# A change to a kernel

A Trainium2 kernel in Tile. Each change is traced through the code before it is run; then its result is given, and at the end why.

## The inputs

From the reference program:

~~~python
D_MODEL = 1024
BATCH = 1
SEQ = 256
DEPTH = 2
PLE_DIM = 256
N_EVEN = (DEPTH + 1) // 2
N_ODD = DEPTH // 2
DA_HEADS = 4
DA_HEAD_DIM = 64
DA_V_DIM = 2 * DA_HEAD_DIM
DA_QK_WIDTH = DA_HEADS * 2 * DA_HEAD_DIM
DA_WIDTH = DA_HEADS * DA_V_DIM
ROPE_THETA = 500000.0
ROT_DIM = DA_HEAD_DIM // 4
Q_BLOCK = 128
SC_WIDTH = 512
SC_WIDTH_CONV = 3
EVEN_IN_WIDTH = 3 * DA_QK_WIDTH // 2 * 2 // 2 * 0 + DA_QK_WIDTH * 2 + DA_WIDTH + 3 * SC_WIDTH
GM_WIDTH = D_MODEL
GM_GROUPS = 8
GM_GROUP_CH = GM_WIDTH // GM_GROUPS
GM_CHUNK = 128
D_FF = 2816
N_EXPERTS = 8
TOP_K = 2
MOE_BLOCK = 256
RMS_EPS = 1e-6
LN_EPS = 1e-5
HEAD_DIM = 64
D_MIX = D_MODEL
N_MIXERS = 4
N_GROUP_HEADS = D_MIX // (N_MIXERS * HEAD_DIM)
QB = 128
NEG = -1e30
TINY = 1e-30
BIG = 1e9
SWA_HEADS = N_GROUP_HEADS
SWA_KV_HEADS = 2
SWA_WINDOW = 128
MLA_HEADS = N_GROUP_HEADS
MLA_Q_RANK = 3 * D_MODEL // 16
MLA_KV_RANK = D_MODEL // 8
MLA_NOPE = 64
MLA_ROPE = 32
MLA_V = 64
ROPE_THETA_2 = 10000.0
NSA_CMP_LEN = 32
def setup_inputs(seed=0):
    out = dict(first_inputs(seed))
    for name, value in second_inputs(seed + 1).items():
        if name != "x":
            out[name + "_2"] = value
    return out
def setup_inputs(seed=0):
    import zlib
    import numpy as np
    out = dict(_drawn_inputs(seed))
    spreads = {}
    factors = {'ln_ple': 3.44,
     'c_ln_b': 4.944,
     'norm_mix_g_2': 8.0,
     'norm_mlp_g_2': 4.542,
     'b_ada_2': 2.674,
     'swa_sinks_2': 28.112,
     'mla_q_norm_g_2': 8.0,
     'mla_kv_norm_g_2': 8.0,
     'nsa_cmp_pos_k_2': 8.0,
     'nsa_cmp_pos_v_2': 31.15,
     'nsa_cmp_k_w1_2': 4.334,
     'nsa_cmp_k_w2_2': 4.198,
     'final_norm_g_2': 8.293}
    for name, (base, spread) in spreads.items():
        noise = np.random.default_rng([zlib.crc32(name.encode()), seed]).standard_normal(out[name].shape)
        drawn = base * np.exp(spread * noise) if base else spread * noise
        out[name] = jnp.asarray(drawn.astype(out[name].dtype))
    for name, factor in factors.items():
        out[name] = (out[name] * factor).astype(out[name].dtype)
    return out
~~~

## The kernel

This version passes the check below. Parts that the changes do not touch are left out, as marked.

~~~python
import contextlib
import math
import concourse.bass as bass
import concourse.tile as tile
from concourse import mybir
F32 = mybir.dt.float32
F32R = mybir.dt.float32r
BF = mybir.dt.bfloat16
I32 = mybir.dt.int32
U32 = mybir.dt.uint32
AF = mybir.ActivationFunctionType
OP = mybir.AluOpType
AX = mybir.AxisListType
# ... lines 14 to 16 left out
KD = 8
# ... lines 18 to 39 left out
class Prog:
    def __init__(self, tc, a, st, look=2, raw=3, dbg=None):
        self.tc, self.nc, self.a, self.st = tc, tc.nc, a, st
# ... lines 43 to 46 left out
        self.adas = iter(())
    def pool(self, name, bufs=1, **k):
        return self.st.enter_context(self.tc.tile_pool(name=name, bufs=bufs, **k))
    def big(self, name, shape, dt=F32):
        return self.p8.tile(shape, dt, tag="B8", name=name)
    def psum(self, tag, name, shape=(128, 512), dt=F32):
        if tag not in self.banks:
            tag = "ac"
        pool = self.pm if tag in ("mm", "st") else self.pp
        return pool.tile(list(shape), dt, tag=tag, name=name, bufs=self.banks[tag])
    def mm(self, name, shape=(128, 512), dt=F32):
        return self.psum("mm", name, shape, dt)
    def ac(self, name, shape=(128, 512), dt=F32):
        return self.psum("ac", name, shape, dt)
# ... lines 61 to 63 left out
    def add(self, gen, name=""):
        if name:
            self.live.add(name)
            def named():
                yield from gen
# ... lines 69 to 93 left out
    def plan(self):
        a = self.a
        ch = []
        def cols(key, w, c0, n=256):
            ch.append((key, [128, KD, n], [(slice(0, n), w[:, c0:c0 + n].rearrange("(k p) n -> p k n", p=128))]))
        def pack(key, w, parts):
            o, segs = 0, []
            for c0, n in parts:
                segs.append((slice(o, o + n), w[:, c0:c0 + n].rearrange("(k p) n -> p k n", p=128)))
                o += n
            ch.append((key, [128, KD, o], segs))
        def rows(key, w, r0, n=256):
            ch.append((key, [128, n // 128, w.shape[1]],
                       [(slice(0, w.shape[1]), w[r0:r0 + n, :].rearrange("(k p) n -> p k n", p=128))]))
# ... lines 108 to 114 left out
        for f in range(12):
# ... lines 116 to 118 left out
            if f > 0:
                rows(("f2", f - 1), a["ffn_w2"][0], 256 * (f - 1))
        rows(("pple", 0), a["ple_proj"][0], 0)
# ... lines 122 to 128 left out
        for n in range(len(steps) + 1):
            if n < len(steps):
                e, f = steps[n]
                for nm, w in (("m1", a["moe_w1"][0, e]), ("m3", a["moe_w3"][0, e])):
                    if f < 5:
                        for h in range(2):
                            ch.append(((nm, e, f, h), [128, 4, 512],
                                       [(slice(0, 512), w[512 * h:512 * h + 512, 512 * f:512 * f + 512]
# ... lines 137 to 139 left out
            if n:
                e, f = steps[n - 1]
                for h in range(2 if f < 5 else 1):
                    rows(("m2", e, f, h), a["moe_w2"][0, e], 512 * f + 256 * h)
        rows(("pple", 1), a["ple_proj"][1], 0)
        for i in range(4):
            cols(("gple", 1, i), a["ple_gate"][1], 256 * i)
        for l in range(2):
# ... lines 148 to 159 left out
            for f in range(17):
                if f < 16:
                    cols(("up", l, f), a["w_up_2"][l], 256 * f)
                if f > 0:
                    rows(("dn", l, f - 1), a["w_down_2"][l], 256 * (f - 1))
# ... lines 165 to 167 left out
    def _load(self):
# ... lines 169 to 171 left out
        for i in range(2):
            t = self.p_raw.tile([128, n, shape[2]], F32, tag="raw", name=f"raw{self.i_load}{i}")
            for sl, src in segs:
                self.nc.sync.dma_start(t[:, :, sl], src[:, n * i:n * i + n])
# ... lines 176 to 178 left out
    def _split(self):
# ... lines 180 to 182 left out
        for raw in self.raws.pop(i):
            hi = self.p_hi.tile(raw.shape, F32R, tag="hi", name=f"hi{i}")
            lo = self.p_lo.tile(raw.shape, F32R, tag="lo", name=f"lo{i}")
            nc.scalar.activation(hi, raw, AF.Copy)
# ... lines 187 to 208 left out
    def hilo(self, hi, lo, src):
        self.nc.scalar.activation(hi, src, AF.Copy)
        self.nc.vector.tensor_sub(lo, src, hi.bitcast(F32))
# ... lines 212 to 224 left out
    def mmT(self, ps, w, x, j, nk=KD, start=True, m=128):
# ... lines 226 to 234 left out
    def mmX(self, ps, x, w, tb, c0=0, nc_=256):
# ... lines 236 to 239 left out
        t = slice(128 * tb, 128 * tb + 128)
        for k in range(KD):
            for p, q in ((xhi, whi), (xhi, wlo), (xlo, whi)):
                nc.tensor.matmul(ps, p[:, k, t], q[:, k, c0:c0 + nc_], start=n == 0, stop=n == 3 * KD - 1,
                                 skip_group_check=True)
                n += 1
    def xt(self, name, n=T):
        return self.p_x.tile([128, KD, n], F32R, tag="X", name=name)
    def begin_x(self, g, sh=None, g2=None):
# ... lines 249 to 254 left out
        if g2 is not None:
            gg = self.p_s.tile([128, KD], F32, tag="gg", name="gg", bufs=1)
# ... lines 257 to 259 left out
    def prep(self, i):
# ... lines 261 to 269 left out
        for n in range(1 if g2 is None else 2):
            sq = (self.p_ph if n else self.p_s).tile([128, 2, T], F32, tag=f"sq{n}", name="sq", bufs=3)
# ... lines 272 to 289 left out
    def get_r(self):
        nc = self.nc
        ssq = self.psum("st", "ssq", (128, 2, 2))
        for n, sq in enumerate(self.sqs):
            for b in range(2):
                nc.tensor.matmul(ssq[:, n, b:b + 1], sq[:, 128 * b:128 * b + 128], self.ones[:, 0:1],
# ... lines 296 to 311 left out
    def spread(self, rc):
        nc = self.nc
        dg = self.p_s.tile([128, 2, 128], F32, tag="diag", name="diag")
        ps = self.psum("st", "rsp", (128, T))
        for b in range(2):
            nc.vector.tensor_scalar(dg[:, b], self.ident, rc[:, b:b + 1], None, op0=OP.mult)
            nc.tensor.matmul(ps[:, 128 * b:128 * b + 128], self.ones, dg[:, b], start=True, stop=True)
        r = self.p_s.tile([128, T], F32, tag="nr", name="nr", bufs=2)
        nc.scalar.activation(r, ps, AF.Copy)
        return r
    def scaled(self, out, ps):
        self.nc.vector.tensor_mul(out, ps, self.r[:, None, :].to_broadcast([128, 2, T]))
    def finish(self, i, ps, gate=None):
        nc = self.nc
        h = self.hT[:, 2 * i:2 * i + 2]
        if gate is None:
            nc.vector.tensor_add(h, h, ps)
        else:
            for j in range(2):
                nc.vector.scalar_tensor_tensor(h[:, j], ps[:, j], gate[:, 2 * i + j:2 * i + j + 1], h[:, j],
                                               op0=OP.mult, op1=OP.add)
        self.prep(i)
    def outproj(self, keys, x, nxt, gate=None):
        for i in range(4):
            w = self.get(keys[i])
            if i == 0:
                self.begin_x(*nxt)
            ps = self.mm("op", (128, 2, T))
            for j in range(2):
                self.mmT(ps[:, j], w, x, 128 * j)
            self.finish(i, ps, gate)
            self.tick(pump=i < 3)
    def ffn(self, nf, up, dkey, nxt, gate=None):
        acc = [self.ac(f"y{i}", (128, 2, T)) for i in range(4)]
        G = {}
        def down(f):
            whi, wlo = self.get(dkey(f))
            ghi, glo = G.pop(f)
            last = f == nf - 1
            if last:
                self.begin_x(*nxt())
            for dt in range(KD):
                ps = acc[dt // 2][:, dt % 2]
                n = 0
                for k in range(2):
                    for p, q in ((whi, ghi), (whi, glo), (wlo, ghi)):
                        self.nc.tensor.matmul(ps, p[:, k, 128 * dt:128 * dt + 128], q[:, k, :],
                                              start=f == 0 and n == 0 and dt % 2 == 0, stop=last and n == 5,
                                              skip_group_check=True)
                        n += 1
                if last and dt % 2:
# ... lines 363 to 369 stand in the diff
                self.tick(pump=f < nf - 1)
        down(nf - 1)
    def gtiles(self):
        ghi = self.p_ph.tile([128, 2, T], F32R, tag="ghi", name="ghi", bufs=2)
        glo = self.p_ph.tile([128, 2, T], F32R, tag="glo", name="glo", bufs=2)
        return ghi, glo
    def setup(self):
        nc, a = self.nc, self.a
        self.p_c = self.pool("const")
        self.p_raw = self.pool("raw", 2 * self.nraw)
        self.p_hi = self.pool("hi", 2 * self.look + 2)
        self.p_lo = self.pool("lo", 2 * self.look + 2)
        self.p_s = self.pool("small", 2)
        self.p_x = self.pool("x", 4)
        self.pm = self.pool("pm", 1, space=PSUM)
    def setup2(self):
        nc, a, c = self.nc, self.a, self.p_c
        xt = self.big("xt", [128, 2, D])
        for q in range(2):
            nc.sync.dma_start(xt[:, :, 512 * q:512 * q + 512],
                              a["x"][0, :, 512 * q:512 * q + 512].rearrange("(b p) d -> p b d", p=128))
        lm = self.p_ph.tile([16, 128], F32, name="lm")
        src = a["ln_mix"]
        nc.scalar.dma_start(lm, bass.AP(tensor=src.tensor, offset=src.offset, ap=[[128, 16], [1, 128]]))
        self.svo = {"ln_mix": 0}
        self.fill()
        jp = self.p_ph.tile([128, 128], F32, name="jp")
        nc.gpsimd.iota(jp, pattern=[[-1, 128]], base=0, channel_multiplier=1, allow_small_or_imprecise_dtypes=True)
        self.ident = c.tile([128, 128], F32, name="ident")
        nc.vector.tensor_scalar(self.ident, jp, 0.0, None, op0=OP.is_equal)
        self.identr = c.tile([128, 128], F32R, name="identr")
        nc.vector.tensor_scalar(self.identr, jp, 0.0, None, op0=OP.is_equal)
        self.ones = c.tile([128, 128], F32, name="ones")
        nc.vector.memset(self.ones, 1.0)
        self.eps_rms = c.tile([128, 1], F32, name="eps_rms")
        nc.vector.memset(self.eps_rms, RMS_EPS)
        self.eps_ln = c.tile([128, 1], F32, name="eps_ln")
        nc.vector.memset(self.eps_ln, LN_EPS)
        self.hT = c.tile([128, KD, T], F32, name="hT")
        ps = self.ac("lmT", (128, 16))
        nc.tensor.transpose(ps, lm, self.ident[:16, :16])
        self.sv = c.tile([128, 224], F32, name="svT_sb")
        nc.vector.tensor_copy(self.sv[:, 0:16], ps)
        self.begin_x(self.col("ln_mix", 0))
        for i in range(4):
            ps = self.ac("xT", (128, 2, T))
            for j in range(2):
                for b in range(2):
                    nc.tensor.transpose(ps[:, j, 128 * b:128 * b + 128],
                                        xt[:, b, 128 * (2 * i + j):128 * (2 * i + j) + 128], self.ident)
            nc.vector.tensor_copy(self.hT[:, 2 * i:2 * i + 2], ps)
            self.prep(i)
        self.pump()
    def vectors(self):
        nc, a = self.nc, self.a
        sv = self.p_ph.tile([112, 128], F32, name="sv")
        nc.gpsimd.memset(sv, 0.0)
        o = 0
        for nm in ("a_subln", "ln_ffn", "ln_ple", "final_norm", "norm_mix_g_2", "norm_mlp_g_2", "final_norm_g_2",
                   "c_2"):
            src = a[nm]
            n = math.prod(src.shape) // 128
            src = bass.AP(tensor=src.tensor, offset=src.offset, ap=[[128, n], [1, 128]])
            nc.sync.dma_start(sv[o:o + n, :], src)
            self.svo[nm] = 16 + o
            o += n
        for nm in ("mla_q_norm_g_2", "mla_kv_norm_g_2"):
            src = a[nm]
            self.svo[nm] = 16 + o
            for l in range(2):
                for d in range(0, src.shape[1], 128):
                    n = min(128, src.shape[1] - d)
                    nc.sync.dma_start(sv[o:o + 1, 0:n], src[l:l + 1, d:d + n])
                    o += 1
        bv = self.p_ph.tile([96, 128], F32, name="bv")
        src = a["b_ada_2"]
        nc.sync.dma_start(bv, bass.AP(tensor=src.tensor, offset=src.offset, ap=[[128, 96], [1, 128]]))
        ps = self.ac("svT", (128, 208))
        nc.tensor.transpose(ps[:, :112], sv, self.ident[:112, :112])
        nc.tensor.transpose(ps[:, 112:208], bv, self.ident[:96, :96])
        nc.vector.tensor_copy(self.sv[:, 16:224], ps)
        self.bada = self.sv[:, 128:224]
    def tables(self):
        nc, c = self.nc, self.p_c
        dn = c.tile([128, 384], F32, name="dn")
        nc.gpsimd.iota(dn[:, :128], pattern=[[-1, 128]], base=0, channel_multiplier=1,
                       allow_small_or_imprecise_dtypes=True)
        nc.gpsimd.iota(dn[:, 128:], pattern=[[-1, 256]], base=128, channel_multiplier=1,
                       allow_small_or_imprecise_dtypes=True)
        self.dn = dn
        self.mb = c.tile([128, 384], F32, name="mb")
        nc.vector.tensor_scalar(self.mb, dn, 0.0, -BIG, op0=OP.is_lt, op1=OP.mult)
        nc.vector.tensor_sub(dn, dn, self.mb)
    def col(self, nm, l=0, n=8):
        o = self.svo[nm] + l * n
        return self.sv[:, o:o + n]
    def late_consts(self):
        nc, c = self.nc, self.p_c
        self.dsw = c.tile([128, 384], F32, name="dsw")
        nc.vector.tensor_scalar(self.dsw, self.dn, 128.0, BIG, op0=OP.is_ge, op1=OP.mult)
        nc.vector.tensor_add(self.dsw, self.dsw, self.dn)
        self.dcm = c.tile([128, 2, 16], F32, name="dcm")
        nc.gpsimd.iota(self.dcm, pattern=[[128, 2], [-16, 16]], base=-31, channel_multiplier=1,
                       allow_small_or_imprecise_dtypes=True)
        t = c.tile([128, 2, 16], F32, name="dcm_t")
        nc.vector.tensor_scalar(t, self.dcm, 0.0, BIG, op0=OP.is_lt, op1=OP.mult)
        self.cval = c.tile([128, 2], F32, name="cval")
        nc.vector.tensor_scalar(self.cval, self.dcm[:, :, 0], 0.0, None, op0=OP.is_ge)
        nc.vector.tensor_add(self.dcm, self.dcm, t)
        self.sinks = c.tile([128, 8], F32, name="sinks")
        s = self.a["swa_sinks_2"]
        nc.scalar.dma_start(self.sinks, bass.AP(tensor=s.tensor, offset=s.offset, ap=[[0, 128], [1, 8]]))
        pi = c.tile([128, 2], F32, name="posb")
        nc.gpsimd.iota(pi, pattern=[[128, 2]], base=0, channel_multiplier=1, allow_small_or_imprecise_dtypes=True)
        self.ropeB = self.rope_tables(pi, FREQ_B, "B")
    def rope_tables(self, pos, freqs, nm):
        nc, c = self.nc, self.p_c
# ... lines 487 to 500 left out
        for cc in (c1, c2, c3):
            nc.vector.scalar_tensor_tensor(ang, k, -cc, ang, op0=OP.mult, op1=OP.add)
# ... lines 503 to 511 left out
        nc.vector.tensor_mul(cos, cos, cos)
        nc.vector.tensor_scalar(cos, cos, -2.0, 1.0, op0=OP.mult, op1=OP.add)
        return cos, sin
    def rope(self, t1, t2, cos, sin, shape, pool, nm):
        nc = self.nc
        u = [pool.tile(list(shape), F32, tag=f"{nm}{i}", name=f"{nm}{i}") for i in range(4)]
        nc.vector.tensor_mul(u[0], t1, cos)
        nc.vector.tensor_mul(u[1], t2, sin)
        nc.vector.tensor_mul(u[2], t2, cos)
        nc.vector.tensor_mul(u[3], t1, sin)
        nc.vector.tensor_sub(t1, u[0], u[1])
        nc.vector.tensor_add(t2, u[2], u[3])
    def ple_proj(self, l):
        nc, a = self.nc, self.a
        pt, hi, lo = self.pt
        w = self.get(("pple", l))
        ps = self.ac("pT", (128, 2, T))
        for k in range(2):
            for b in range(2):
                nc.tensor.transpose(ps[:, k, 128 * b:128 * b + 128], pt[:, b, 128 * k:128 * k + 128], self.ident)
        self.hilo(hi, lo, ps)
        pp = self.big("pp", [128, KD, T])
        for i in range(4):
            ps = self.ac("pps", (128, 2, T))
            for j in range(2):
                self.mmT(ps[:, j], w, (hi, lo), 128 * (2 * i + j), nk=2)
            self.nc.scalar.activation(pp[:, 2 * i:2 * i + 2], ps, AF.Copy)
        return pp
    def ple(self, l, nxt):
        nc = self.nc
        p = self.p_ph
        pt = p.tile([128, 2, T], F32, name="pt")
        nc.scalar.dma_start(pt, self.a["p"][l, 0].rearrange("(b q) e -> q b e", q=128))
        self.pt = (pt, p.tile([128, 2, T], F32R, name="pThi"), p.tile([128, 2, T], F32R, name="pTlo"))
        pp = self.ple_proj(l)
        x = self.nx[0:2]
        for i in range(4):
            w = self.get(("gple", l, i))
            ps = self.mm("pg", (128, 2, T))
            for j in range(2):
                self.mmT(ps[:, j], w, x, 128 * j)
            if i == 0:
                self.begin_x(*nxt)
            sg = self.p_ph.tile([128, 2, T], F32, tag="sg", name="sg", bufs=2)
            self.scaled(sg, ps)
            nc.scalar.activation(sg, sg, AF.Sigmoid)
            nc.vector.tensor_mul(sg, sg, pp[:, 2 * i:2 * i + 2])
            h = self.hT[:, 2 * i:2 * i + 2]
            nc.vector.tensor_add(h, h, sg)
            self.prep(i)
            self.mods()
# ... lines 563 to 599 stand in the diff
    def da_mixer(self):
        nc, a = self.nc, self.a
        p = self.p_ph
        posi = p.tile([128, 2], I32, name="posi")
        nc.scalar.dma_start(posi, a["positions"].rearrange("o (b p) -> p (o b)", p=128))
        posf = p.tile([128, 2], F32, name="posf")
        lpt = p.tile([128, 4, 64], F32, name="lpt")
        s = a["a_lambda"]
        nc.scalar.dma_start(lpt, bass.AP(tensor=s.tensor, offset=s.offset, ap=[[0, 128], [64, 4], [1, 64]]))
        lpp = p.tile([128, 2, 64], F32, name="lpp")
        lsum = p.tile([128, 2], F32, name="lsum")
        cw = p.tile([128, 4, 3], F32, name="cw")
        nc.scalar.dma_start(cw, a["a_conv_w"][0].rearrange("(c p) w -> p c w", p=128))
        zc = p.tile([128, 4, T + 2], F32, name="zc")
        nc.gpsimd.memset(zc[:, :, 0:2], 0.0)
        qp = self.big("qp", [128, 4, 2, T])
        nc.gpsimd.memset(qp[64:128, :, 0], 0.0)
        nc.gpsimd.memset(qp[0:64, :, 1], 0.0)
        kT = p.tile([128, 4, T], F32, name="kT")
        v = p.tile([128, 2, 512], F32, name="v")
        x = self.nx[0:2]
        qk = self.big("qk", [128, 2, 1024])
        xhi, xlo = self.xt("ahi"), self.xt("alo")
        oA = {}
        for i in range(6):
            w = self.get(("ain", i))
            ps = self.mm("qkv", (128, 2, 256))
            for tb in range(2):
                self.mmX(ps[:, tb], x, w, tb)
            for tb in range(2):
                o = qk[:, tb, 256 * i:256 * i + 256] if i < 4 else v[:, tb, 256 * (i - 4):256 * (i - 3)]
                nc.scalar.activation(o, ps[:, tb], AF.Identity, scale=self.rc[:, tb:tb + 1])
            if i == 0:
                self.da_tables(posi, posf, lpt, lpp, lsum)
            if i == 1:
                self.vectors()
            if i == 3:
                cos, sin = self.ropeA
                qv = qk.rearrange("p b (h d) -> p b h d", d=64)
                cb = cos[:, :, None, :].to_broadcast([128, 2, 16, 8])
                sb = sin[:, :, None, :].to_broadcast([128, 2, 16, 8])
                self.rope(qv[:, :, :, 0:8], qv[:, :, :, 8:16], cb, sb, (128, 2, 16, 8), p, "ra")
            self.tick()
        def trans(h):
            ps = self.ac("qkT", (128, 512))
            for c0 in (0, 512):
                for b in range(2):
                    nc.tensor.transpose(ps[:, c0 // 2 + 128 * b:c0 // 2 + 128 * b + 128],
                                        qk[:, b, c0 + 128 * h:c0 + 128 * h + 128], self.ident)
            nc.scalar.activation(qp[0:64, h, 0], ps[0:64, 0:256], AF.Copy)
            nc.scalar.activation(qp[64:128, h, 1], ps[64:128, 0:256], AF.Copy)
# ... lines 651 to 654 left out
        nc.vector.tensor_scalar(self.subg, self.col("a_subln", 0, 1), 1.0 - (0.8 - 0.6 * math.exp(0.0)), None,
# ... lines 656 to 662 left out
        for n, i in enumerate((8, 10, 9, 11, 6, 7)):
# ... lines 664 to 668 left out
            if i in (8, 9):
                csb = p.tile([128, 2, T], F32, tag="csb", name="csb")
                nc.vector.tensor_mul(csb, ps, self.r2[:, None, :].to_broadcast([128, 2, T]))
# ... lines 672 to 686 left out
    def da_norm(self, i, oA, xhi, xlo):
        nc, p = self.nc, self.p_ph
        while len([h for h in oA if h // 2 == i]) < 2:
            yield
# ... lines 691 to 698 left out
        yield
        ps = self.ac("onT", (128, 2, T))
        for h in (0, 1):
            o = oA[2 * i + h]
            for b in range(2):
                nc.vector.tensor_scalar(o[:, b], o[:, b], r[:, 2 * h + b:2 * h + b + 1], None, op0=OP.mult)
                nc.tensor.transpose(ps[:, h, 128 * b:128 * b + 128], o[:, b], self.ident)
        sl = slice(2 * i, 2 * i + 2)
# ... lines 707 to 709 left out
    def da_tables(self, posi, posf, lpt, lpp, lsum):
        nc, p = self.nc, self.p_ph
# ... lines 712 to 714 left out
        nc.vector.tensor_reduce(lsum, lpp, axis=AX.X, op=OP.add)
# ... lines 716 to 726 left out
    def softmax(self, s, nm, e, sm, sink=None):
        nc = self.nc
        nc.vector.tensor_reduce(nm[:, 0:1], s[:, 0:128], axis=AX.X, op=OP.max, negate=sink is None)
        nc.vector.tensor_reduce(nm[:, 1:2], s[:, 128:384], axis=AX.X, op=OP.max, negate=sink is None)
# ... lines 731 to 734 left out
    def ptrans(self, e, nm):
        nc = self.nc
        ps = self.psum("pT", "pTp", (128, 384))
        for i, (c, o) in enumerate(((0, 0), (128, 128), (256, 256))):
            nc.tensor.transpose(ps[:, o:o + 128], e[:, c:c + 128], self.ident)
# ... lines 740 to 744 left out
    def da_head(self, h, qp, kT, v, oA):
        nc, p = self.nc, self.p_ph
        S = []
        for c in range(2):
            ps = self.psum("S", "S", (128, 384))
            self.scores(ps, qp[:, h, c], kT[:, h])
            S.append(ps)
        yield
        E = []
        sm = p.tile([128, 2, 2], F32, tag="sm", name="sm", bufs=4)
        nm = p.tile([128, 2, 2], F32, tag="nm", name="nm", bufs=4)
# ... lines 756 to 760 left out
        yield
        nc.vector.reciprocal(sm, sm)
        nc.vector.tensor_scalar(sm[:, 1], sm[:, 1], self.nlam, None, op0=OP.mult)
        for b, sl in ((0, slice(0, 128)), (1, slice(128, 384))):
# ... lines 765 to 767 left out
        yield
        ps = self.ptrans(E[0], "w")
        pt = p.tile([128, 384], F32, tag="pt", name="pt", bufs=2)
        nc.scalar.activation(pt, ps, AF.Copy)
        yield
        o = self.psum("oT", "oT", (128, 2, 128))
        hs = slice(128 * h, 128 * h + 128)
# ... lines 775 to 778 left out
        nc.scalar.activation(oA[h], o, AF.Copy)
    def gm_consts(self):
        nc, a = self.nc, self.a
        p = self.p_ph
# ... lines 783 to 786 left out
        nc.vector.tensor_mul(ws, ws, tri[:, None, :].to_broadcast([128, 8, 128]))
        self.wsT = p.tile([128, 8, 128], F32, name="wsT")
        for i in range(2):
            ps = self.ac("wsT", (128, 4, 128))
            for j in range(4):
                nc.tensor.transpose(ps[:, j], ws[:, 4 * i + j], self.ident)
# ... lines 793 to 801 left out
    def gm_mixer(self):
        nc = self.nc
        p = self.p_ph
        x = self.nx[0:2]
        v = self.big("gv", [128, 2, 1024])
        u = self.big("gu", [128, KD, T])
        xhi, xlo = self.xt("ghi8"), self.xt("glo8")
        sums = p.tile([128, 2, 4], F32, name="lns")
        for i in range(4):
# ... lines 811 to 819 left out
            self.mods()
            self.tick()
        def ln():
            mu = p.tile([128, 2], F32, name="lnmu")
            nc.vector.tensor_reduce(mu, sums, axis=AX.X, op=OP.add)
# ... lines 825 to 831 left out
            yield
            for tb in range(2):
# ... lines 834 to 836 left out
                yield
# ... lines 838 to 847 left out
        for i in range(4):
# ... lines 849 to 855 left out
            nc.vector.tensor_add(t, ps, self.cbs.rearrange("p (g s) -> p g s", s=128)[:, 2 * i:2 * i + 2, None, :]
                                 .to_broadcast([128, 2, 2, 128]))
# ... lines 858 to 861 left out
    def moe(self, nxt):
        nc, a = self.nc, self.a
        p = self.p_ph
        rw = p.tile([128, KD, NE], F32, name="rw")
        nc.scalar.dma_start(rw, a["router_w"][0].rearrange("(k p) e -> p k e", p=128))
        rwh = p.tile([128, KD, NE], F32R, name="rwh")
        rwl = p.tile([128, KD, NE], F32R, name="rwl")
# ... lines 869 to 879 left out
        nc.scalar.activation(lgs, lg, AF.Copy)
        lp = self.ac("lg", (128, 2, NE))
        for b in range(2):
            nc.tensor.transpose(lp[:, b], lgs[:, 128 * b:128 * b + 128], self.ident[:NE, :NE])
# ... lines 884 to 887 left out
        for s in range(2):
            for b in range(2):
                for q in range(2):
# ... lines 891 to 895 left out
                    if q:
                        nc.scalar.activation(o, ps.bitcast(F32), AF.Copy)
# ... lines 898 to 924 left out
        nc.vector.tensor_reduce(cnt, rk[:, 2], axis=AX.X, op=OP.max)
# ... lines 926 to 939 left out
        self.hilo(ghl[:, :, :, 2], ghl[:, :, :, 3], self.rc[:, :, None].to_broadcast([128, 2, NE]))
# ... lines 941 to 951 left out
        def slotsT(S, ST, gs):
# ... lines 953 to 963 left out
            nc.vector.tensor_reduce(gs, pg, axis=AX.X, op=OP.add)
# ... lines 965 to 968 left out
        def gather(pair):
            if pair % 2:
                g = [self.big("xgh", [128, KD, 2, 128], F32R), self.big("xgl", [128, KD, 2, 128], F32R)]
            else:
                g = [self.xt(n).rearrange("p k (e t) -> p k e t", e=2) for n in ("xgh", "xgl")]
            for s in range(2):
                for i in range(4):
# ... lines 976 to 982 left out
                    if i % 2:
                        nc.scalar.activation(o, ps, AF.Copy)
                    else:
                        nc.vector.tensor_copy(o, ps)
                    yield
# ... lines 988 to 992 left out
        def up(e, f, prev):
# ... lines 994 to 1013 left out
            nc.scalar.activation(t[:, :n], H[0][:, :n], AF.Silu, scale=gs[:, e, 1:2])
# ... lines 1015 to 1017 left out
        def gtrans(e, f):
            nf = 4 if f < 5 else 2
            t = G.pop((e, f))
            ps = self.psum("gT", "gTp", (128, 4, 128))
            for j in range(nf):
                nc.tensor.transpose(ps[:, j], t[:, 128 * j:128 * j + 128], self.ident)
            hi = p.tile([128, 4, 128], F32R, tag="gth", name="gth", bufs=2)
            lo = p.tile([128, 4, 128], F32R, tag="gtl", name="gtl", bufs=2)
            self.hilo(hi[:, :nf], lo[:, :nf], ps[:, :nf])
            GT[e, f] = hi, lo
        def down(e, f):
            nf = 4 if f < 5 else 2
            hi, lo = GT.pop((e, f))
            if f == 0:
                Y[e] = [self.psum("Y", "Y0", (128, 512)), self.psum("Y", "Y1", (128, 512))]
            for h in range(nf // 2):
# ... lines 1034 to 1042 left out
        def combine(e):
# ... lines 1044 to 1046 left out
            for q in range(2):
                sl = slice(512 * q, 512 * q + 512)
# ... lines 1049 to 1051 left out
            yield
            for i in range(4):
# ... lines 1054 to 1064 left out
                yield
# ... lines 1066 to 1079 left out
    def moe_rest(self, xtk, S0, ST0, gs0, cni, rks, slots, slotsT):
        nc, a, tc = self.nc, self.a, self.tc
        p = self.p_ph
        n = nc.values_load(cni[0:1, 0:1], min_val=0, max_val=T)
        with tc.If(n > 128):
# ... lines 1085 to 1089 left out
            xg = p.tile([128, KD, 128], F32, tag="yl", name="xg2", bufs=1)
            W = [self.big("w20", [128, 2048]), self.big("w21", [128, 2048])]
            P = [self.ac("P20"), self.ac("P21")]
            Y = [self.psum("Y", "Y20"), self.psum("Y", "Y21")]
# ... lines 1094 to 1099 left out
            for e in range(NE):
# ... lines 1101 to 1110 left out
                for f in range(11):
                    for ps, nm in zip(H, ("moe_w1", "moe_w3")):
                        w = W[nw % 2].rearrange("p (k n) -> p k n", k=KD)
# ... lines 1114 to 1116 left out
                        for k in range(KD):
                            nc.tensor.matmul(ps, xg[:, k], w[:, k], start=k == 0, stop=k == KD - 1)
                    nc.scalar.activation(t, H[0], AF.Silu, scale=gs[:, e, 1:2])
                    nc.vector.scalar_tensor_tensor(t, H[1], gs[:, e, 1:2], t, op0=OP.mult, op1=OP.mult)
                    for j in range(2):
                        nc.tensor.transpose(gT[:, j], t[:, 128 * j:128 * j + 128], self.ident)
# ... lines 1123 to 1142 left out
    def small_weights(self, l):
        nc, a = self.nc, self.a
        p = self.p_ph
        s = {}
        def ld(nm, shape, src):
            t = p.tile(shape, F32, name=f"{nm}")
            nc.scalar.dma_start(t, src)
# ... lines 1150 to 1157 left out
    def group(self, ps, w, x, c0, m, bias, half=None):
        nc = self.nc
        self.mmT(ps[:m, :T + 2], w, x, c0, m=m)
        t = self.p_ph.tile([128, T], F32, tag="zt", name="zt", bufs=3)
# ... lines 1162 to 1164 left out
    def mix2(self, l):
        nc = self.nc
        p = self.p_ph
# ... lines 1168 to 1172 left out
        def col():
            self.nb += 1
            return bias[:, self.nb - 1:self.nb]
        def groups(key, *ms):
# ... lines 1177 to 1179 left out
            for m in ms:
                ps = self.mm("zp", (128, T + 2))
                b = col()
# ... lines 1183 to 1188 left out
        def put(out, tb, rows=slice(0, 128), scale=1.0, cols=slice(0, T), b=None):
            t, b0 = tb
            nc.scalar.activation(out, t[rows, cols], AF.Identity, bias=(b0 if b is None else b)[rows], scale=scale)
        def transposed(z, m, out, row0=0):
            ps = self.ac("zT", (128, 2, 128))
            for b in range(2):
                nc.tensor.transpose(ps[:, b, :m], z[row0:row0 + m, 128 * b:128 * b + 128],
                                    self.ident[row0:row0 + m, row0:row0 + m])
            nc.vector.tensor_copy(out, ps[:, :, :m])
        def values(nm, tb, m=128):
# ... lines 1199 to 1201 left out
            yield o
            transposed(z, m, o)
        zq0, zkv = groups("c0", 128, 128)
# ... lines 1205 to 1208 left out
        z1, zsv = groups("c1", 108, 128)
        m1 = p.tile([128, T], F32, name="cq1")
        put(m1[:108], z1, slice(0, 108))
        gl = p.tile([128, 2, 12], F32, name="gl")
        kpe = p.tile([128, 2, 32], F32, name="kpe")
        ps = self.ac("z1T", (128, 2, 44))
        for b in range(2):
            nc.tensor.transpose(ps[:, b], m1[64:108, 128 * b:128 * b + 128], self.ident[64:108, 64:108])
# ... lines 1217 to 1224 left out
        def padded(key, nm, place):
            t = p.tile([128, 4, T], F32, tag="qz", name=nm, bufs=2)
            for h in range(4):
                z = slice(0, 64) if place[h] else slice(64, 128)
                nc.gpsimd.memset(t[z, h], 0.0)
            r = groups(key, 128, 128)
            for i, tb in enumerate(r):
                b = col()
                nc.vector.tensor_scalar(b, tb[1], 0.125, None, op0=OP.mult)
                for h in (2 * i, 2 * i + 1):
                    d = slice(64 * place[h], 64 * place[h] + 64)
                    q = slice(64 * (h % 2), 64 * (h % 2) + 64)
# ... lines 1237 to 1243 left out
        zk, zc = groups("c3", 128, 128)
        k = p.tile([128, T], F32, name="swk")
        put(k, zk)
        cc = {}
        for i, nm in enumerate("kv"):
            t = p.tile([128, T], F32, name="c" + nm + "2")
            d = slice(64 * i, 64 * i + 64)
            nc.vector.tensor_scalar(t[0:64], zc[0][d], zc[1][d], None, op0=OP.add)
            nc.vector.tensor_scalar(t[64:128, 0:T - 1], zc[0][d, 1:T], zc[1][d], None, op0=OP.add)
            cc[nm] = t
# ... lines 1254 to 1258 left out
        self.add(self.compress(l, cc, p))
        nq = padded("c4", "nsq", (0, 0, 0, 0))
        zk, zv = groups("c5", 128, 128)
# ... lines 1262 to 1280 left out
        for i, tb in enumerate(groups("c7", 128, 128)):
            put(mk[:, i], tb)
        vv = [values(f"mbv{i}", tb) for i, tb in enumerate(groups("c8", 128, 128))]
# ... lines 1284 to 1290 left out
        if self.r1 is not None:
            r, g = self.r1
            for k in range(KD):
# ... lines 1294 to 1297 left out
    def head(self, po, kt, h, q, k, v, dist, slope, ahi, alo, sink=None, gate=None, part=(True, True), scale=None):
        nc, p = self.nc, self.p_ph
        ps = self.psum("S", "S", (128, 384))
        self.scores(ps, q, k)
        yield
# ... lines 1303 to 1307 left out
        nm = p.tile([128, 2], F32, tag="nm", name="nm", bufs=4)
# ... lines 1309 to 1315 left out
        yield
# ... lines 1317 to 1319 left out
        for b, sl in ((0, slice(0, 128)), (1, slice(128, 384))):
            nc.vector.tensor_scalar(s[:, sl], s[:, sl], sm[:, b:b + 1], None, op0=OP.mult)
        yield
        pp = self.ptrans(s, "w")
        pt = p.tile([128, 384], F32, tag="pt", name="pt", bufs=2)
        nc.scalar.activation(pt, pp, AF.Copy)
        yield
        self.pv_out(po, kt, h, ahi, alo, part, lambda out, a, b: self.pv(out, v[:, 0], v[:, 1], pt, a, b))
    def pv_out(self, po, kt, h, ahi, alo, part, f):
        nc = self.nc
        kk = kt + h // 2
        if h % 2 == 0 and part[0]:
            po[kk] = self.psum("oT", "oT", (128, T))
# ... lines 1333 to 1336 left out
    def cmp_head(self, po, h, q, slope, ahi, alo, gate):
        nc, p = self.nc, self.p_ph
        ps = self.psum("S", "Sc", (128, 2, 16))
        for b in range(2):
            nc.tensor.matmul(ps[:, b, :15], q[:, 128 * b:128 * b + 128], self.kcmp[:, :15], start=True, stop=True)
        yield
# ... lines 1343 to 1345 left out
        nm = p.tile([128, 2], F32, tag="nm", name="nm", bufs=4)
        sm = p.tile([128, 2], F32, tag="sm", name="sm", bufs=4)
        nc.vector.tensor_reduce(nm, sv, axis=AX.X, op=OP.max, negate=True)
        for b in range(2):
            nc.scalar.activation(sv[:, b], sv[:, b], AF.Exp, bias=nm[:, b:b + 1], accum_out=sm[:, b:b + 1])
        yield
# ... lines 1352 to 1356 left out
        yield
        pp = self.psum("pT", "cTp", (16, T))
        for b in range(2):
            nc.tensor.transpose(pp[:15, 128 * b:128 * b + 128], sv[:, b], self.ident)
        pt = p.tile([16, T], F32, tag="cpt", name="cpt", bufs=1)
        nc.scalar.activation(pt[:15], pp[:15], AF.Copy)
        yield
# ... lines 1364 to 1366 left out
    def compress(self, l, cc, p):
# ... lines 1368 to 1371 left out
        for x in "kv":
# ... lines 1373 to 1375 left out
            nc.tensor.transpose(pp, sw["pos" + x], self.ident[:16, :16])
# ... lines 1377 to 1379 left out
            c = cc[x]
            for j in range(2):
                src = c[:, 16 * j:16 * j + 240].rearrange("p (n j i) -> p j n i", j=8, i=2)[:, :, :, 0]
                nc.vector.tensor_tensor(blk[:, 8 * j:8 * j + 8, :15], src,
                                        pos[:, 8 * j:8 * j + 8, None].to_broadcast([128, 8, 15]), op=OP.add)
            yield
# ... lines 1386 to 1390 left out
            nc.scalar.activation(hT[:, :15], ps[:, :15], AF.Copy)
# ... lines 1392 to 1400 left out
            yield
# ... lines 1402 to 1408 left out
            yield
    def mla_pre(self, l, m0, m1, mk_, kpe, ahi, alo):
        nc, sw, p = self.nc, self.sw, self.p_ph
# ... lines 1412 to 1414 left out
        gq = self.col("mla_q_norm_g_2", l, 2)
        nc.vector.tensor_scalar(m0, m0, gq[:, 0:1], None, op0=OP.mult)
        nc.vector.tensor_scalar(m1[:64], m1[:64], gq[:64, 1:2], None, op0=OP.mult)
        nc.vector.tensor_scalar(mk_, mk_, self.col("mla_kv_norm_g_2", l, 1), None, op0=OP.mult)
        yield
        ps = self.ac("mss", (128, 2, 2))
        for b in range(2):
            s = slice(128 * b, 128 * b + 128)
            nc.tensor.matmul(ps[:, 0, b:b + 1], sq[0][:, s], self.ones[:, 0:1], start=True, stop=False)
            nc.tensor.matmul(ps[:, 0, b:b + 1], sq[1][:64, s], self.ones[:64, 0:1], start=False, stop=True)
            nc.tensor.matmul(ps[:, 1, b:b + 1], sq[2][:, s], self.ones[:, 0:1], start=True, stop=True)
# ... lines 1426 to 1430 left out
        yield
# ... lines 1432 to 1434 left out
        for b in range(2):
            s = slice(128 * b, 128 * b + 128)
# ... lines 1437 to 1441 left out
            yield
# ... lines 1443 to 1445 left out
            yield
        cos, sin = self.ropeB
        cb4 = cos[:, :, None, :].to_broadcast([128, 2, 4, 16])
        sb4 = sin[:, :, None, :].to_broadcast([128, 2, 4, 16])
        self.rope(qm[:, :, :, 64:80], qm[:, :, :, 80:96], cb4, sb4, (128, 2, 4, 16), p, "rb")
        self.rope(kpe[:, :, 0:16], kpe[:, :, 16:32], cos, sin, (128, 2, 16), p, "rc")
        nc.vector.tensor_copy(km[:, :, :, 64:96], kpe[:, :, None, :].to_broadcast([128, 2, 4, 32]))
        yield
        qk = self.big("mqk", [96, 4, 512])
        for h in range(4):
            ps = self.ac("mqT", (128, 512))
            for b in range(2):
                nc.tensor.transpose(ps[:96, 128 * b:128 * b + 128], qm[:, b, h], self.ident)
                nc.tensor.transpose(ps[:96, 256 + 128 * b:256 + 128 * b + 128], km[:, b, h], self.ident)
            nc.scalar.activation(qk[:, h], ps[:96], AF.Copy)
            if h % 2:
                yield
# ... lines 1463 to 1466 left out
    def mod_in(self, l, half):
        mod = self.mod[l]
        o = 24 * half
        g = self.p_c.tile([128, 8], F32, name=f"G{l}{half}")
        nm = "norm_mlp_g_2" if half else "norm_mix_g_2"
        self.nc.vector.scalar_tensor_tensor(g, mod[:, o + 8:o + 16], 1.0, self.col(nm, l), op0=OP.add, op1=OP.mult)
        return g, mod[:, o:o + 8]
    def mlp2(self, l):
        nc = self.nc
        p = self.p_ph
# ... lines 1477 to 1486 left out
                nc.vector.tensor_mul(t[:, j], P[j][:, :T], self.r)
                nc.vector.tensor_scalar(t[:, j], t[:, j], P[j][:, T:T + 1], 0.0, op0=OP.add, op1=OP.max)
            nc.scalar.activation(t, t, AF.Square)
            g = self.gtiles()
            self.hilo(g[0], g[1], t)
            return g
        self.ffn(16, up, lambda f: ("dn", l, f),
                 lambda: self.mod_in(1, 0) if l == 0 else (self.col("final_norm_g_2"),), self.mod[l][:, 40:48])
    def ffn1(self):
        nc = self.nc
        x = self.nx[0:2]
        def up(f):
            H = []
            for nm in ("f1", "f3"):
                w = self.get((nm, f))
                ps = self.mm("H", (128, 2, T))
                for j in range(2):
                    self.mmT(ps[:, j], w, x, 128 * j)
                H.append(ps)
                self.tick()
            t = self.p_ph.tile([128, 2, T], F32, tag="gu", name="gu", bufs=2)
            u = self.p_ph.tile([128, 2, T], F32, tag="gv", name="gv", bufs=2)
            self.scaled(t, H[0])
            nc.scalar.activation(t, t, AF.Silu)
            self.scaled(u, H[1])
            nc.vector.tensor_mul(t, t, u)
            g = self.gtiles()
            self.hilo(g[0], g[1], t)
            return g
        self.ffn(11, up, lambda f: ("f2", f), lambda: (self.col("ln_ple", 0),))
    @contextlib.contextmanager
    def phase(self, name, nbig, **banks):
        tp = self.tc.tile_pool
        with tp(name="ph_" + name, bufs=1, reuse_waits="tile") as p, \
                tp(name="big_" + name, bufs=nbig, reuse_waits="tile") as p8, \
                tp(name="ps_" + name, bufs=1, space=PSUM, reuse_waits="tile") as pp:
            self.p_ph, self.p8, self.pp = p, p8, pp
            self.banks = dict(mm=3, st=1, ac=4)
            self.banks.update(banks)
            yield
    def build(self):
        nc = self.nc
        self.plan()
        self.setup()
        self.r1 = None
        with self.phase("pre", 1):
            self.setup2()
        with self.phase("da", 2):
            x = self.da_mixer()
            self.outproj([("aout", i) for i in range(4)], x, (self.col("ln_ffn", 0),))
        self.dump("h1", self.hT)
# ... lines 1538 to 1544 stand in the diff
                self.ple(0, (self.col("ln_mix", 1),))
                self.mods(32)
            self.dump("h3", self.hT)
        with self.phase("gm", 2):
            x = self.gm_mixer()
            self.outproj([("cout", i) for i in range(4)], x, (self.col("ln_ffn", 1),))
        self.dump("h4", self.hT)
        with self.phase("moe", 4, Y=2, ac=2):
            self.moe((self.col("ln_ple", 1),))
        self.dump("h5", self.hT)
        with self.phase("ple1", 1):
            self.late_consts()
            self.ple(1, self.mod_in(0, 0) + (self.col("final_norm"),))
        for l in range(2):
            with self.phase(f"m{l}", 2, S=1, oT=1, ac=2):
                x = self.mix2(l)
                self.outproj([("wout", l, i) for i in range(4)], x, self.mod_in(l, 1), self.mod[l][:, 16:24])
# ... lines 1562 to 1568 stand in the diff
        r = self.r
        g = self.col("final_norm_g_2")
        for k in range(KD):
            nc.vector.scalar_tensor_tensor(self.hT[:, k], self.hT[:, k], g[:, k:k + 1], r, op0=OP.mult, op1=OP.mult)
        with self.phase("fin", 1):
            o = self.big("out", [128, 2, D])
            for b in range(2):
                for q in range(2):
                    ps = self.ac("oTp", (128, 512))
                    for j in range(4):
                        nc.tensor.transpose(ps[:, 128 * j:128 * j + 128],
                                            self.hT[:, 4 * q + j, 128 * b:128 * b + 128], self.ident)
                    if q:
                        nc.scalar.activation(o[:, b, 512:1024], ps, AF.Copy)
                    else:
                        nc.vector.tensor_copy(o[:, b, 0:512], ps)
                nc.sync.dma_start(self.a["out"][0, 128 * b:128 * b + 128, :], o[:, b])
_INS = ['x', 'p', 'positions', 'ln_mix', 'ln_ffn', 'ln_ple', 'a_w_in', 'a_lambda', 'a_subln', 'a_conv_w', 'a_w_out',
        'ffn_w1', 'ffn_w3', 'ffn_w2', 'c_w_in', 'c_ln_g', 'c_ln_b', 'c_w_s', 'c_b_s', 'c_w_out', 'router_w', 'moe_w1',
        'moe_w3', 'moe_w2', 'ple_gate', 'ple_proj', 'final_norm', 'c_2', 'norm_mix_g_2', 'norm_mlp_g_2', 'w_ada_2',
        'b_ada_2', 'w_in_2', 'w_out_2', 'swa_sinks_2', 'mla_q_norm_g_2', 'mla_kv_norm_g_2', 'mla_w_uq_2',
        'mla_w_ukv_2', 'nsa_cmp_pos_k_2', 'nsa_cmp_pos_v_2', 'nsa_cmp_k_w1_2', 'nsa_cmp_k_w2_2', 'nsa_cmp_v_w1_2',
        'nsa_cmp_v_w2_2', 'w_up_2', 'w_down_2', 'final_norm_g_2']
def build(tc, args, dbg=None):
    with contextlib.ExitStack() as st:
        Prog(tc, args, st, dbg=dbg).build()
def kernel(**inputs):
    import numpy as _np
    import concourse.bacc as _bacc
    from concourse.bass_utils import run_bass_kernel_spmd as _run
    nc = _bacc.Bacc("TRN2", target_bir_lowering=False, num_devices=1)
    arrays, args = {}, {}
    for name in _INS:
        x = _np.ascontiguousarray(inputs[name])
        arrays[f"in_{name}_dram"] = x
        args[name] = nc.dram_tensor(f"in_{name}_dram", x.shape, mybir.dt.from_np(x.dtype), kind="ExternalInput").ap()
    args["out"] = nc.dram_tensor("out_0_dram", (1, T, D), F32, kind="ExternalOutput").ap()
    with tile.TileContext(nc) as tc:
        build(tc, args)
    r = _run(nc, [arrays], core_ids=[0])
    return r.results[0]["out_0_dram"]
~~~

## The check

Each version is built for the chip and then run in the instruction-level simulator with its race detector on. The run must end, and the outputs must be finite and agree with the reference within bounds. A version can fail by a data race, a semaphore race, a deadlock, NaN or inf, wrong values, a read of memory that it has not written, or a refusal by the build. The simulator fills memory that was never written with NaN and refuses most reads of bytes that still belong to an earlier tile. Tile gives a tile its slot at its first write; tiles of one tag take their slots in the order in which the code first writes them, while other ready work may be reordered; a deadlock over slots is found when the kernel is built.

## Change 1, to the kernel above

~~~diff
--- before.py
+++ after.py
@@ -363,7 +363,7 @@
                     self.finish(dt // 2, acc[dt // 2], gate)
         for f in range(nf):
             G[f] = up(f)
-            self.mods(2 if nf == 11 or f % 2 else 1)
+            self.mods(3 if nf == 11 and f % 4 else 2)
             self.tick()
             if f:
                 down(f - 1)
@@ -563,37 +563,39 @@
             self.tick(pump=i < 3)
     def ada_init(self):
         nc = self.nc
-        self.cact = self.p_c.tile([128, 8], F32, name="cact")
-        nc.scalar.activation(self.cact, self.col("c_2"), AF.Silu)
+        p = self.p_ph
         self.mod = [self.p_c.tile([128, 48], F32, name=f"mod{l}") for l in range(2)]
-    def ada(self, pool, *groups):
-        nc = self.nc
-        for l, g in groups:
-            acc = pool.tile([128, 2048], F32, tag="adacc", name="adacc", bufs=1)
-            for k in range(KD):
-                w = pool.tile([128, 2048], F32, tag="adaw", name="adaw")
-                nc.sync.dma_start(w, self.a["w_ada_2"][l, 128 * k:128 * k + 128, 2048 * g:2048 * g + 2048])
-                for h in range(2):
-                    s = slice(1024 * h, 1024 * h + 1024)
-                    if k:
-                        nc.vector.scalar_tensor_tensor(acc[:, s], w[:, s], self.cact[:, k:k + 1], acc[:, s],
-                                                       op0=OP.mult, op1=OP.add)
-                    else:
-                        nc.vector.tensor_scalar(acc[:, s], w[:, s], self.cact[:, 0:1], None, op0=OP.mult)
-                if k < KD - 1:
-                    yield
-            row = pool.tile([1, 2048], F32, tag="adarow", name="adarow", bufs=1)
-            for j in range(4):
-                ps = self.psum("st", "adaps", (1, 512))
-                nc.tensor.matmul(ps, self.ones[:, 0:1], acc[:, 512 * j:512 * j + 512], start=True, stop=True)
-                nc.scalar.activation(row[:, 512 * j:512 * j + 512], ps, AF.Copy)
-            rows = pool.tile([16, 128], F32, tag="adarows", name="adarows", bufs=1)
-            nc.sync.dma_start(rows, row)
-            ps = self.psum("st", "adaT", (128, 16))
-            nc.tensor.transpose(ps, rows, self.ident[:16, :16])
-            o = 16 * g
-            nc.vector.tensor_add(self.mod[l][:, o:o + 16], ps, self.bada[:, 48 * l + o:48 * l + o + 16])
+        cc = p.tile([64, 16], F32, name="cc")
+        nc.scalar.dma_start(cc, self.a["c_2"][0].rearrange("(k g) -> k g", g=16))
+        nc.scalar.activation(cc, cc, AF.Silu)
+        cb = p.tile([64, 16, 8], F32, name="ccb")
+        nc.vector.tensor_copy(cb, cc[:, :, None].to_broadcast([64, 16, 8]))
+        ps = self.psum("st", "cT", (128, 64))
+        nc.tensor.transpose(ps, cb.rearrange("k g c -> k (g c)"), self.ident[:64, :64])
+        self.cact = self.p_c.tile([128, 64], F32, name="cact")
+        nc.vector.tensor_copy(self.cact, ps)
+        self.csel = self.p_c.tile([128, 8], F32, name="csel")
+        nc.vector.tensor_reduce(self.csel, self.ident.rearrange("p (g c) -> p c g", c=8), axis=AX.X, op=OP.add)
+    def ada(self, pool, l):
+        nc = self.nc
+        acc = pool.tile([128, 768], F32, tag="adacc", name="adacc", bufs=1)
+        src = self.a["w_ada_2"][l].rearrange("(k g) (c n) -> (g c) k n", g=16, c=8)
+        for k0 in range(0, 64, 2):
+            w = pool.tile([128, 2, 768], F32, tag="adaw", name="adaw")
+            nc.sync.dma_start(w, src[:, k0:k0 + 2])
+            for j in range(2):
+                k = k0 + j
+                if k:
+                    nc.vector.scalar_tensor_tensor(acc, w[:, j], self.cact[:, k:k + 1], acc, op0=OP.mult, op1=OP.add)
+                else:
+                    nc.vector.tensor_scalar(acc, w[:, j], self.cact[:, 0:1], None, op0=OP.mult)
             yield
+        ps = self.psum("st", "adaps", (128, 6, 8))
+        for j in range(6):
+            nc.tensor.matmul(ps[:, j], acc[:, 128 * j:128 * j + 128], self.csel, start=True, stop=True)
+        nc.vector.tensor_add(self.mod[l].rearrange("p (c j) -> p j c", j=6), ps,
+                             self.bada[:, 48 * l:48 * l + 48].rearrange("p (c j) -> p j c", j=6))
+        yield
     def mods(self, n=1):
         for _ in range(n):
             next(self.adas, None)
@@ -1538,7 +1540,7 @@
         with self.tc.tile_pool(name="ada0", bufs=2, reuse_waits="tile") as pool:
             with self.phase("ffn", 1):
                 self.ada_init()
-                self.adas = self.ada(pool, (0, 0), (0, 1), (0, 2))
+                self.adas = self.ada(pool, 0)
                 self.ffn1()
             self.dump("h2", self.hT)
             with self.phase("ple0", 1):
@@ -1562,7 +1564,7 @@
             self.dump(f"m{l}", self.hT)
             with self.phase(f"f{l}", 1), self.tc.tile_pool(name=f"ada1{l}", bufs=2, reuse_waits="tile") as pool:
                 if l == 0:
-                    self.adas = self.ada(pool, (1, 0), (1, 1), (1, 2))
+                    self.adas = self.ada(pool, 1)
                 self.mlp2(l)
                 self.mods(16)
             self.dump(f"f{l}", self.hT)
~~~

### Trace

1. The diff, hunk by hunk.
 - `ffn`: the per-trip count becomes `self.mods(3 if nf == 11 and f % 4 else 2)`.
 - `ada_init`: `cc` [64,16] and `ccb` [64,16,8] in `p_ph`; `cT` in PSUM tag `st`; `cact` grows to [128,64] in `p_c`; new `csel` [128,8].
 - `ada(pool, l)`: one `adacc` [128,768], 32 loads `adaw` [128,2,768], one PSUM tile `adaps` [128,6,8], one add into `mod[l]`. The `adarow` and `adarows` hops go.
 - `build`: the two generator calls take `0` and `1`.

2. `cc` and `cact`. `cc[k, g]` holds element 16k+g of `c_2`, written by the scalar DMA and then put through Silu in place. `cb[k, g, c]` repeats it over c = 0..7, 512 bytes per partition. The transpose takes [64,128] with `ident[:64, :64]` and gives [128,64], so `cact[8g+c, k]` is silu(c[16k+g]). `vectors` counts 1024 elements of `c_2` for its 8 rows, which agrees with 64×16. The `[0]` needs a leading dim of 1; the shape is not printed, but `BATCH = 1` fits it. One PSUM input, fp32 output: legal on VectorE. All four tiles are written before they are read.

3. `csel`. The view `"p (g c) -> p c g"` of `ident` is [128,8,16]; the sum over the last axis gives 1 where p % 8 == c, else 0. `ident` was written in `setup2`. This is a free-axis reduce, which the Trainium skill gives to VectorE. It closes here.

4. The weight view. For `"(k g) (c n) -> (g c) k n"`, g=16, c=8, n is 768. Strides: g 6144, c 768, k 98304, n 1. Since 8·768 = 6144, (g c) is one partition dim of step 768 and count 128. First load k0=0 reads k 0,1; a middle one k0=32 reads 32,33; the last k0=62 reads 62,63, with row 16·63+15 = 1023. This is in bounds. On the SBUF side partitions sit in dim 0.

5. Accumulation. At k=0 `tensor_scalar` overwrites `acc`; k=1..63 add in place. `adaw` has two slots under the pool's `bufs=2`; load k0=4 reuses the slot of k0=0 after its reads, an order Tile tracks. Per partition the new pool needs 3072 + 2·6144 = 15360 bytes, against at least 24576 before, so space shrinks.

6. The last matmuls. `ps[m, j, c]` = sum over p of `acc[p, 128j+m]·csel[p, c]`, which is element 768c+128j+m, that is column 6c+j of `mod`. `"p (c j) -> p j c"` with j=6 addresses column 6c+j on both `mod[l]` and `bada`. Does the second `start=True` in the same bank spoil the first? The PSUM page of the Trainium skill says that it clears bits, not data; each of the six groups is one matmul, and nothing later accumulates. The values are right.

7. Tag `st`, one slot. `cT`, `adaps`, `ssq` and `rsp` are each written and then read off at once in the printed code; no printed code holds one across a `mods` call. No cycle appears.

8. How many `next` calls does `ada` need? The `yield` inside `for k0` is met 32 times. Call 1 does k0=0, call 17 does k0=32, call 32 does k0=62 and stops at that `yield`. Only call 33 leaves the loop, runs the six matmuls and writes `mod[l]`.

9. For l=0. `ffn1` has nf=11: f=0,4,8 give 2 each, the other eight give 3, so 30 calls. `ple(0, ...)` calls `self.mods()` four times: call 33 falls at i=2. `self.mods(32)` follows in any case. The first read of `mod[0]` is `self.mod_in(0, 0)` for `ple1`, later. `pool` ada0 is open throughout. Closed.

10. For l=1. `self.adas = self.ada(pool, 1)` is set in phase `f0`, and then `mlp2(0)` runs `ffn(16, ...)`. With nf=16 the condition is false, so each trip gives 2: after f=0, 2 calls; after f=7, 16; after f=15, 32. All 32 chunks are done, but call 33 has not happened.

11. Who reads `mod[1]` first? After the loop comes `down(nf - 1)`, where `last` is true and `self.begin_x(*nxt())` runs. `nxt` is `lambda: self.mod_in(1, 0) if l == 0 else ...`. `mod_in(1, 0)` issues `scalar_tensor_tensor(g, mod[:, o + 8:o + 16], ...)` on `self.mod[1]`, columns 8..15, and hands on `mod[:, 0:8]` as the shift. The only printed write of `mod[1]` is the add in call 33, reached in `self.mods(16)` after `self.mlp2(l)` returns. Thus the read precedes the write in the code.

12. Could a call elsewhere make up the missing one? The loop of `ffn`, `down`, `finish` and `mods` are printed and hold no further call. Lines 1477 to 1486, the head of `up` in `mlp2`, as well as `tick` and `prep`, are left out. As a check on the count: before the change `ada` needed 8 calls per group, 24 in all, and `ffn(16, ...)` gave 8·2 + 8·1 = 24 exactly. Columns 0..15 came from group 0, complete after call 8, so the read was safe by far. The new version writes all 48 columns at once, in its last call, which removes that margin.

13. Can Tile's dependency tracking move the write ahead? It orders accesses as the code issues them; a read issued before any write of that tile has no producer to wait for. `mod[1]` is a `p_c` tile with no earlier write, so its bytes at that read are not its own data.

14. Weighing. The layout arithmetic, PSUM use, space and the l=0 schedule hold. The l=1 schedule is one `next` short before `mod_in(1, 0)`, and this holds on every schedule, unless an unprinted line adds a call. The forecast is a read of `mod[1]` before it is written; NaN downstream would be the consequence if that read were let through.

Verdict before the run: it reads memory that it has not written, or goes out of bounds (chance of passing: 10 in 100).

### Result

The version read memory that it had not written, or went out of bounds.

~~~text
RuntimeError: Attempt to read data for sbuf tensor mod1_1650 (id: 222) accessed memory that's uninitialized
~~~

## Trying a fix

Steps 8, 10 and 11 found this fault. The tensor `mod1_1650` is `self.mod[1]`, read by `mod_in(1, 0)` after 32 calls while its write waits for call 33. The `yield` after `k0 = 62` is the surplus one; the old generator had none after its last chunk.

~~~diff
--- before.py
+++ after.py
@@ -590,5 +590,6 @@
                 else:
                     nc.vector.tensor_scalar(acc, w[:, j], self.cact[:, 0:1], None, op0=OP.mult)
-            yield
+            if k0 < 62:
+                yield
         ps = self.psum("st", "adaps", (128, 6, 8))
         for j in range(6):
~~~

Call 32, at f=15 of `ffn(16, ...)`, now also runs the six matmuls and the add, ahead of `down(nf - 1)` and its `mod_in(1, 0)`. The count is exact, with no margin. For l=0 the write moves one call earlier, still before `ple1`. No tile is added and `adaps` is read off at once. The remaining risk is wrong values in the new layout that the first fault hid, and the recounted indices speak against that. Chance of passing: 91 in 100.

The patched version passed the check.

The run confirms that one `next` call was missing, and it bears out the new layout's values in the simulator; the patched version was not run on a chip. The patch cures the fault: the add into `mod[1]` now comes before `mod_in(1, 0)`. It keeps the whole change and gives up only the pause between the last chunk and the matmuls. A third call at f=0 of `ffn(16, ...)` would be another place.

## Why change 1 failed

The rule comes from the code and the runs: a tile's producer must be issued before its reader, since Tile orders only accesses that the code has issued.

The kernel before the change had 24 calls for 24 needed, and columns 0..15 were complete after call 8.

On a chip the same program would use stale SBUF bytes as layer 1's scale and shift; the code's order settles that harm.

The trace in hindsight. Steps 8, 10 and 11 decided it, and they hold. Step 12 left open the head of `up` in `mlp2`, `tick` and `prep`; the first result settles that none of them made up the missing call in time. Step 2's shape of `c_2` rested on `BATCH = 1`; the patched version keeps that `[0]` and passes, so it holds. Step 7 says that the printed code reads `ssq` off at once, but that read lies in the left-out lines of `get_r`; that no deadlock arises over tag `st` is shown by the passing run. The trace named no second fault, and the run of the patched version showed none.

To carry over. When work is spread over a generator stepped by fixed counts, count the `next` calls up to the one that runs the write that the first reader needs, and compare with the calls made before that reader. A `yield` after the last chunk costs one more call, and merging the writes of several groups into the final call removes any earlier margin.
